# A change to a kernel

A Trainium2 kernel in raw Bass. Each change is traced through the code before it is run; then its result is given, and at the end why.

## The inputs

From the reference program:

~~~python
D_MODEL = 2048
BATCH = 1
SEQ = 256
DEPTH = 1
CHUNK = 64
D_MIX = D_MODEL
N_GROUPS = 4
GROUP_W = D_MIX // N_GROUPS
HEAD_DIM = 64
A_HEADS = GROUP_W // HEAD_DIM
A_HEAD_DIM = HEAD_DIM
A_LORA_W = 64
A_LORA_A = 64
A_LORA_G = 128
A_GN_EPS = A_HEAD_DIM * 1e-5
B_HEADS = GROUP_W // HEAD_DIM
B_HEAD_DIM = HEAD_DIM
IDX_HEADS = 4
IDX_DIM = 64
TOPK_MAX = 256
Q_BLOCK = 128
C_HEADS = GROUP_W // HEAD_DIM
C_HEAD_DIM = HEAD_DIM
LEFT_CHUNKS = 8
REL_CLIP = 256
D_HEADS = GROUP_W // HEAD_DIM
D_KEY_DIM = HEAD_DIM // 2
D_VAL_DIM = HEAD_DIM
RET_GN_EPS = 1e-5
D_FF = 256 * ((8 * D_MODEL // 3 + 255) // 256)
CONV_W = 3
LN_EPS = 1e-5
DEEPNORM_ALPHA = (2 * DEPTH) ** 0.25
DEEPNORM_BETA = (8 * DEPTH) ** -0.25
A_SPLITS = (GROUP_W, GROUP_W, GROUP_W, A_LORA_W, A_LORA_A, A_LORA_G)
B_SPLITS = (GROUP_W, B_HEAD_DIM, B_HEAD_DIM, IDX_HEADS * IDX_DIM, IDX_DIM, IDX_HEADS)
C_SPLITS = (GROUP_W, GROUP_W, GROUP_W)
A_COLS = sum(A_SPLITS)
B_COLS = sum(B_SPLITS)
def setup_inputs(seed: int = 0) -> dict:
    key = jax.random.key(seed)
    ks = iter(jax.random.split(key, 32))
    nrm = lambda shape, scale: jax.random.normal(next(ks), shape, F32) * scale
    L = DEPTH
    return {
        'x': nrm((BATCH, SEQ, D_MODEL), 1.0),
        'c': nrm((BATCH, D_MODEL), 1.0),
        'w_mod': nrm((L, D_MODEL, 6 * D_MODEL), 0.2 * D_MODEL ** -0.5),
        'b_mod': nrm((L, 6 * D_MODEL), 0.01),
        'w_in': nrm((L, D_MODEL, N_IN), D_MODEL ** -0.5),
        'rwkv_mu': jax.random.uniform(next(ks), (L, A_COLS), F32),
        'rwkv_w0': jax.random.uniform(next(ks), (L, GROUP_W), F32, -6.0, 1.0),
        'rwkv_w2': nrm((L, A_LORA_W, GROUP_W), 0.1 * A_LORA_W ** -0.5),
        'rwkv_a0': nrm((L, GROUP_W), 0.1),
        'rwkv_a2': nrm((L, A_LORA_A, GROUP_W), 0.1 * A_LORA_A ** -0.5),
        'rwkv_g2': nrm((L, A_LORA_G, GROUP_W), A_LORA_G ** -0.5),
        'rwkv_kk': 0.85 + nrm((L, GROUP_W), 0.05),
        'rwkv_ka': 1.0 + nrm((L, GROUP_W), 0.05),
        'rwkv_rk': nrm((L, A_HEADS, A_HEAD_DIM), 0.1),
        'rwkv_ln_g': 1.0 + nrm((L, GROUP_W), 0.02),
        'rwkv_ln_b': nrm((L, GROUP_W), 0.02),
        'chunk_rel_bias': nrm((L, C_HEADS, 2 * REL_CLIP + 1), 0.1),
        'w_out': nrm((L, D_MIX, D_MODEL), DEEPNORM_BETA * D_MIX ** -0.5),
        'ln1_g': 1.0 + nrm((L, D_MODEL), 0.02),
        'ln1_b': nrm((L, D_MODEL), 0.02),
        'w_up': nrm((L, D_MODEL, 2 * D_FF), D_MODEL ** -0.5),
        'conv_w': nrm((L, CONV_W, D_FF), CONV_W ** -0.5),
        'conv_b': nrm((L, D_FF), 0.02),
        'w_down': nrm((L, D_FF, D_MODEL), DEEPNORM_BETA * D_FF ** -0.5),
        'ln2_g': 1.0 + nrm((L, D_MODEL), 0.02),
        'ln2_b': nrm((L, D_MODEL), 0.02),
    }
def setup_inputs(seed=0):
    import zlib
    import numpy as np
    out = dict(_drawn_inputs(seed))
    spreads = {}
    factors = {'b_mod': 3.5,
     'rwkv_w2': 8.0,
     'rwkv_a0': 8.0,
     'rwkv_a2': 8.0,
     'rwkv_kk': 8.0,
     'rwkv_ka': 7.767,
     'rwkv_ln_g': 25.128,
     'rwkv_ln_b': 26.469,
     'chunk_rel_bias': 41.836,
     'ln1_g': 2.714,
     'ln1_b': 2.771,
     'conv_b': 8.0,
     'ln2_g': 22.997,
     'ln2_b': 22.07}
    for name, (base, spread) in spreads.items():
        noise = np.random.default_rng([zlib.crc32(name.encode()), seed]).standard_normal(out[name].shape)
        drawn = base * np.exp(spread * noise) if base else spread * noise
        out[name] = jnp.asarray(drawn.astype(out[name].dtype))
    for name, factor in factors.items():
        out[name] = (out[name] * factor).astype(out[name].dtype)
    return out
~~~

## The kernel

This version passes the check below. Parts that the changes do not touch are left out, as marked.

~~~python
import concourse.bass as bass
from concourse import mybir
from contextlib import ExitStack
D, T, P = 2048, 256, 128
KT = D // P
CHUNK, HD = 64, 64
GW = 512
HEADS = GW // HD
D_FF = 256 * ((8 * D // 3 + 255) // 256)
FT = D_FF // P
A_COLS, B_COLS, C_COLS, D_COLS = 3 * GW + 256, GW + 2 * HD + 4 * 64 + 64 + 4, 3 * GW, 2 * 256 + 2 * GW
B0, C0, D0 = A_COLS, A_COLS + B_COLS, A_COLS + B_COLS + C_COLS
# ... lines 13 to 18 left out
RING = 4
AHEAD = 3
N_IN_BLOCKS, N_OUT_BLOCKS, N_UP, N_DOWN_BLOCKS = 12, 4, D_FF // 512, 4
CH_IN = KT // 2
CH_DOWN = FT // 2
N0_OUT = N_IN_BLOCKS * CH_IN
N0_UP = N0_OUT + N_OUT_BLOCKS * CH_IN
N0_DOWN = N0_UP + 2 * N_UP * CH_IN
N_ALL = N0_DOWN + N_DOWN_BLOCKS * CH_DOWN
# ... lines 28 to 34 stand in the diff
N_EVAC_IN = [4, 4, 4, 1, 2, 2, 2, 2, 2, 2, 2, 2]
LEVELS = 6
CB = dict(ident=0, level=128, level0t=128 + 7 * 128, su=128 + 8 * 128, iu=128 + 9 * 128,
          ret=128 + 10 * 128, slope=128 + 13 * 128, dist=128 + 21 * 128, band=128 + 24 * 128)
CB_W = 128 + 27 * 128
PR = dict(mu=0, w0=14, a0=18, kk=22, ka=26, rk=30, conv_b=34, conv2=34 + FT,
          conv0=128, conv1=128 + FT, ln1_g=128 + 2 * FT, ln1_b=128 + 2 * FT + 16)
# ... lines 42 to 44 left out
RW_DVE = ["ar", "inv0"] + [f"{s}{l}" for l in range(1, LEVELS + 1) for s in ("x", "d")] + ["gf", "state"]
# ... lines 46 to 50 left out
K_BLOCK, R_BLOCK, V_BLOCK, QI_BLOCK, LORA = 0, 1, 2, 3, "lora"
A_TILES = {K_BLOCK: 4, LORA: 12, R_BLOCK: 0, V_BLOCK: 8}
def chunk_at(n):
# ... lines 54 to 57 left out
    if n < 4 * CH_IN:
        return QI_BLOCK, 4 * (n - GROUPS * GROUP_CHUNKS), 4
    b, j = divmod(n, CH_IN)
    return b, 2 * j, 2
DONE_IN = {23: K_BLOCK, 24: LORA, 26: R_BLOCK, 28: V_BLOCK, 32: QI_BLOCK} | \
          {CH_IN * (b + 1): b for b in range(4, N_IN_BLOCKS)}
DONE_AT = {b: n for n, b in DONE_IN.items()}
MIXED = {K_BLOCK: 0, LORA: 4, R_BLOCK: 6, V_BLOCK: 10}
EARLY = [11, 15]
# ... lines 67 to 94 left out
def mod_turns():
    turns, part, q = {}, 4, 4 * KT + MODS_BESIDE_H
    for k in range(2 * N_IN_BLOCKS * CH_IN):
# ... lines 98 to 103 left out
    assert part == 8 and q == MODS_IN, (part, q)
# ... lines 105 to 107 left out
def encoder_layer(nc, x, c, w_mod, b_mod, w_in, rwkv_mu, rwkv_w0, rwkv_w2, rwkv_a0, rwkv_a2, rwkv_g2,
# ... lines 109 to 111 left out
    ALU, ACT, AX = mybir.AluOpType, mybir.ActivationFunctionType, mybir.AxisListType
    ds = bass.ds
    base = (nc.sbuf_base + 63) // 64 * 64
    def sb(name, shape, off_kb, dt=f32):
        return nc.alloc_sbuf_tensor_at(name, shape, dt, offset=base + int(off_kb * 1024))
# ... lines 117 to 124 stand in the diff
    FLO = sb("FLO", [P, FT, T], 80 + FT, f32r)
    MODR = sb("MODR", [P, RING, MOD_W], 80)
    ACC = sb("ACC", [P, 2, MOD_W], 96)
    PA = sb("PA", [P, 14, T], 104)
    DQK, DV, DG = sb("DQK", [P, 4, T], 104), sb("DV", [P, 2, GW], 108), sb("DG", [P, 2, GW], 112)
# ... lines 130 to 150 left out
    STD, BIA = sb("STD", [P, 2, 384], 157.25), sb("BIA", [P, HEADS, T], 160.25)
    X0, X1 = sb("X0", [P, 2, D], 176), sb("X1", [P, 2, D], 176)
    YG = [sb(f"Y{g}", [P, 2, GW], 176 + 4 * i) for i, g in enumerate("ABCD")]
    YA, YD = YG[0], YG[3]
    XT, HTMP = sb("XT", [P, KT, T], 120), sb("HTMP", [P, 4, T], 172)
# ... lines 156 to 162 stand in the diff
    CBT = sb("CBT", [P, CB_W], 200.75, bf16)
    PROW = sb("PROW", [P, 3, P], 172)
    GF, SF = sb("GF", [P, 4, T], 194), sb("SF", [P, 4, T], 201)
    def cf(name, n=128):
        return CFT[:, CF[name]:CF[name] + n]
# ... lines 168 to 175 left out
    OMU, CC = SM[:, 0:14], SM[:, 16:32]
# ... lines 177 to 181 left out
    CCOL, CC4 = SM[:, 204:220], SM[:, 184:188]
    BST, MV = SM[:, 56:104], SM[:, 104:112]
    SCG, SHB, CONV = SM[:, 120:136], SM[:, 136:152], SM[:, 152:168]
    with ExitStack() as ctx:
        def sem(name):
            return ctx.enter_context(nc.semaphore(name))
        G = [ctx.enter_context(nc.psum_tensor(f"G{i}", [P, 512], f32)) for i in range(4)]
        M = [ctx.enter_context(nc.psum_tensor(f"M{i}", [P, 512], f32)) for i in range(4)]
        raw_in = [sem(f"raw_in{i}") for i in range(RING)]
        mod_in = [sem(f"mod_in{i}") for i in range(RING)]
        hi_done, lo_done = sem("hi_done"), sem("lo_done")
        w_used = sem("w_used")
        evac = [sem("evac_even"), sem("evac_odd")]
        mod_done, mod_sum, mod_col = sem("mod_done"), sem("mod_sum"), sem("mod_col")
        c_in, cf_in, x_in, prow_in = sem("c_in"), sem("cf_in"), sem("x_in"), sem("prow_in")
        late_in, lnp_in, ln2_in, bias_in = sem("late_in"), sem("lnp_in"), sem("ln2_in"), sem("bias_in")
        pcol_pe, pcol_done, silu_c = sem("pcol_pe"), sem("pcol_done"), sem("silu_c")
        xt_pe, xt_act = sem("xt_pe"), sem("xt_act")
        h_new, h_hi, h_lo = sem("h_new"), sem("h_hi"), sem("h_lo")
        mixed, gates = sem("mixed"), sem("gates")
        kn_sq, kn_pe, kn_sqrt = sem("kn_sq"), sem("kn_pe"), sem("kn_sqrt")
        rw_pe, rw_act, rw_dve = sem("rw_pe"), sem("rw_act"), sem("rw_dve")
        lora_pe, prep_dve, prep_act = sem("lora_pe"), sem("prep_dve"), sem("prep_act")
        lnab_in = sem("lnab_in")
        centred, squared, var_sum, std_done = sem("centred"), sem("squared"), sem("var_sum"), sem("std_done")
        a_gate, a_done = sem("a_gate"), sem("a_done")
        ix_pe, ix_act, ix_dve, sel_done = sem("ix_pe"), sem("ix_act"), sem("ix_dve"), sem("sel_done")
        at_s, at_max, at_exp, at_turn, at_pt, at_pv, at_y = (sem("at_" + n) for n in
                                                            ("s", "max", "exp", "turn", "pt", "pv", "y"))
        ret_s, ret_m, ret_pv, ret_y, d_done = (sem("ret_" + n) for n in ("s", "m", "pv", "y", "done"))
        y_pe, y_hi, y_lo = sem("y_pe"), sem("y_hi"), sem("y_lo")
        gb_dve, gb_pe, gb_act = sem("gb_dve"), sem("gb_pe"), sem("gb_act")
# ... lines 214 to 219 stand in the diff
        EV = []
        for b in range(N_IN_BLOCKS):
# ... lines 222 to 228 stand in the diff
        RAW_SHIFT = raw_count(N0_OUT) - 16 * (N0_OUT // RING + 1)
        def pair(b):
            if b == V_BLOCK:
                return M[0], M[1]
            return (M[2],) if b == LORA else (G[2 * (b % 2)], G[2 * (b % 2) + 1])
        def out_pair(b):
            return G[2 * (b % 2)], G[2 * (b % 2) + 1]
# ... lines 236 to 245 left out
        def _(sp):
# ... lines 247 to 253 left out
            for g, name, src, n in [
                    (0, "mu", r128(rwkv_mu), 14), (0, "w0", r128(rwkv_w0), 4), (0, "a0", r128(rwkv_a0), 4),
                    (0, "kk", r128(rwkv_kk), 4), (0, "ka", r128(rwkv_ka), 4),
                    (0, "rk", rwkv_rk.rearrange("a (j h) d -> (a j) (h d)", h=2), 4),
                    (0, "conv_b", r128(conv_b), FT), (0, "conv2", cw(2), FT), (1, "conv0", cw(0), FT),
                    (1, "conv1", cw(1), FT), (1, "ln1_g", r128(ln1_g), KT), (1, "ln1_b", r128(ln1_b), KT)]:
# ... lines 260 to 264 left out
            cols = {K_BLOCK: [(GW, GW)], LORA: [(3 * GW, 256)], R_BLOCK: [(0, GW)], V_BLOCK: [(2 * GW, GW)],
# ... lines 266 to 272 left out
            for n in range(N0_OUT):
                b, kt, kts = chunk_at(n)
                if n == 0:
                    sp.wait_ge(mod_done, 10)
# ... lines 277 to 285 left out
                if n >= RING:
                    sp.wait_ge(lo_done, n - RING + 1)
# ... lines 288 to 295 left out
            with sp.Fori(0, N_OUT_BLOCKS) as b:
                for j in range(CH_IN):
                    sp.wait_ge(lo_done, b * CH_IN + (N0_OUT + j - RING + 1))
                    sp.dma_start(RAW[:, j % RING, :, :], wo[:, 2 * j:2 * j + 2, ds(b * 512, 512)])\
                      .then_inc(raw_in[j % RING], 16)
            with sp.Fori(0, N_UP) as i:
                for j in range(2 * CH_IN):
                    half, jj = divmod(j, CH_IN)
                    sp.wait_ge(lo_done, i * (2 * CH_IN) + (N0_UP + j - RING + 1))
# ... lines 305 to 307 left out
            for b in range(N_DOWN_BLOCKS):
                for j in range(CH_DOWN):
                    n = N0_DOWN + b * CH_DOWN + j
                    sp.wait_ge(lo_done, n - RING + 1)
                    sp.dma_start(RAW[:, n % RING, :, :], wd[:, 2 * j:2 * j + 2, b * 512:(b + 1) * 512])\
                      .then_inc(raw_in[n % RING], 16)
                if b == 0:
                    sp.wait_ge(w_used, N0_DOWN)
# ... lines 316 to 318 left out
            for n in range(4):
                t, cols = 1 - n // 2, slice(n % 2 * (D // 2), (n % 2 + 1) * (D // 2))
                sp.wait_ge(out_ready[t], n % 2 + 1)
                sp.dma_start(ov[:, t, cols], X1[:, t, cols]).then_inc(out_sent, 16)
            sp.wait_ge(out_sent, 64)
        @block.gpsimd
        def _(pool):
            pool.memset(CU[:, :, 0:1], 0.0).then_inc(zeroed, 1)
            pool.memset(EPS[:, 0:1], LN_EPS).then_inc(zeroed, 1)
            wm = w_mod[0].rearrange("(p t) n -> p t n", t=KT)
            wm6 = w_mod[0].rearrange("(p t) (s n) -> p t s n", t=KT, s=6)
            for q in range(4 * KT):
                m, t = divmod(q, KT)
                if q >= RING:
                    pool.wait_ge(mod_done, q - RING + 1)
                pool.dma_start(MODR[:, t % RING, :].rearrange("p (s n) -> p s n", s=2),
                               wm6[:, t, 0:2, m * 512:(m + 1) * 512]).then_inc(mod_in[t % RING], 16)
            def parts(first, last):
                with pool.Fori(first, last) as m:
                    for t in range(KT):
                        pool.wait_ge(mod_done, m * KT + (t - RING + 1))
                        pool.dma_start(MODR[:, t % RING, :], wm[:, t, ds(m * MOD_W, MOD_W)])\
                            .then_inc(mod_in[t % RING], 16)
# ... lines 342 to 348 stand in the diff
            pool.dma_start(LN1G[:, :], ln1_g[0, :].partition_broadcast(P)).then_inc(lnp_in, 16)
# ... lines 350 to 363 stand in the diff
                        .then_inc(x1_done, 1)
            for n, c0 in enumerate(range(0, D, 512)):
                for t in range(2):
# ... lines 367 to 375 stand in the diff
                pool.tensor_tensor(X1[:, 1, cols], X1[:, 1, cols], LN2B[:, cols], ALU.add).then_inc(out_ready[1], 1)
        @block.scalar
        def _(act):
            def split_hi(n):
# ... lines 380 to 383 left out
                if n >= RING:
                    act.wait_ge(w_used, n - RING + 1)
                if n // CH_IN == 5:
                    for dst, src in dup_views(WHI, s):
                        ins = act.activation(dst, src, ACT.Copy)
                    ins.then_inc(hi_done, 1)
                else:
                    act.activation(WHI[:, s, :, :], RAW[:, s, :, :], ACT.Copy).then_inc(hi_done, 1)
            def split_hi_at(s, groups, n):
                act.wait_ge(raw_in[s], groups * 16 + (RAW_SHIFT + 16))
                act.wait_ge(w_used, n + (1 - RING))
                act.activation(WHI[:, s, :, :], RAW[:, s, :, :], ACT.Copy).then_inc(hi_done, 1)
            act.wait_ge(c_in, 16)
            act.activation(CSG, CCOL, ACT.Sigmoid).then_inc(silu_c, 1)
            for g, (dst, n) in enumerate([(PCOL[:, 0:122], 122), (PCOL[:, 128:248], 120), (BMC[:, :], 96)]):
                act.wait_ge(pcol_pe, g + 1)
                act.activation(dst, M[g][:, 0:n], ACT.Copy).then_inc(pcol_done, 1)
            for r in range(8):
                act.wait_ge(xt_pe, r + 1)
                act.activation(XT[:, 2 * r:2 * r + 2, :], G[r % 4][:, :], ACT.Copy).then_inc(xt_act, 1)
            for n in range(AHEAD):
                split_hi(n)
            for kt in range(KT):
# ... lines 407 to 410 left out
                act.activation(HHI[:, kt, :], HTMP[:, kt % 4, :], ACT.Copy).then_inc(h_hi, 1)
            def evac_in(b):
                act.wait_ge(w_used, DONE_AT[b])
                banks = pair(b)
                if b in A_TILES:
                    for i in range(2 * len(banks)):
                        j = A_TILES[b] + i
                        act.activation(PA[:, j, :], banks[i // 2][:, (i % 2) * T:(i % 2) * T + T],
                                       ACT.Copy, scale=OMU[:, j:j + 1]).then_inc(mixed, 1)
                    return
                e = evac[b % 2]
                if b == QI_BLOCK:
                    act.activation(BQI[:, :, :], banks[0][:, :], ACT.Copy).then_inc(e, 1)
# ... lines 424 to 427 left out
                elif b == 5:
                    act.activation(BK[:, :, :], banks[0][:, :], ACT.Copy).then_inc(e, 1)
                    act.activation(BVW[:, :, :], banks[1][:, 0:256].rearrange("p (t n) -> p t n", t=2)[:, :, 0:68],
                                   ACT.Copy).then_inc(e, 1)
                elif b == 7:
                    for i in range(2):
                        act.activation(CK[:, 2 * i:2 * i + 2, :], banks[i][:, :], ACT.Copy).then_inc(e, 1)
                elif b in (8, 10):
                    for i in range(2):
                        act.activation((CV if b == 8 else DV)[:, i, :], banks[i][:, :], ACT.Copy).then_inc(e, 1)
                elif b == 11:
                    for i in range(2):
                        act.activation(DG[:, i, :], banks[i][:, :], ACT.Sigmoid).then_inc(gates, 1)
            def setup(what):
# ... lines 442 to 451 left out
                elif what == "squares":
                    act.wait_ge(evac[0], EV[K_BLOCK])
# ... lines 454 to 517 left out
            def attention(g, h):
# ... lines 519 to 528 left out
                if 1 <= h <= HEADS:
# ... lines 530 to 533 left out
                    act.activation(PTB[:, i % 2, :], M[2][:, 0:384], ACT.Copy).then_inc(at_pt, 1)
            def retention(a):
                if a == 4:
                    act.wait_ge(ret_pv, HEADS)
                    for t in range(2):
                        act.activation(YD[:, t, :], M[2 + t][:, :], ACT.Copy).then_inc(ret_y, 1)
# ... lines 540 to 570 left out
            def y_tiles(rs):
                for r in rs:
                    act.wait_ge(y_pe, r + 1)
                    act.activation(HHI[:, 2 * r:2 * r + 2, :], M[r % 4][:, :], ACT.Copy).then_inc(y_hi, 1)
# ... lines 575 to 583 left out
            for nb in range(4):
                act.wait_ge(gb_pe, nb + 1)
                act.activation(GB1[:, nb * 512:(nb + 1) * 512], M[nb][:, :], ACT.Copy).then_inc(gb_act, 1)
            for n in range(N0_OUT + 6, N0_UP):
# ... lines 588 to 592 left out
            for kt in range(KT):
                act.wait_ge(h_new, KT + kt + 1)
                act.activation(HHI[:, kt, :], HTMP[:, kt % 4, :], ACT.Copy).then_inc(h_hi, 1)
                if kt in EARLY:
                    split_hi(N0_UP + AHEAD + EARLY.index(kt))
            def up_block(i, early=0):
                for j in range(2 * CH_IN):
                    if j >= early:
                        split_hi_at((j + AHEAD) % RING, i * (2 * CH_IN // RING) + (N0_UP + j + AHEAD) // RING,
# ... lines 602 to 623 stand in the diff
                        act.activation(GB2[:, nb * 512:(nb + 1) * 512], M[nb][:, :], ACT.Copy).then_inc(gb_act, 1)
            for t in range(2):
                act.wait_ge(ln_var, 3 + t)
                act.activation(MV[:, 4 * t + 2:4 * t + 3], MV[:, 4 * t + 1:4 * t + 2], ACT.Sqrt,
                               bias=EPS[:, 0:1]).then_inc(ln_std, 1)
        @block.vector
        def _(dve):
            own = [0, None]
            def mark(ins):
                own[0] += 1
                return ins.then_inc(dve_own, 1)
            def settle():
                dve.wait_ge(dve_own, own[0] if own[1] is None else own[1] + own[0])
            def split_lo(n):
# ... lines 638 to 641 left out
                if n // CH_IN == 5:
                    for (dst, src), (h, _) in zip(dup_views(WLO, s), dup_views(WHI, s)):
                        ins = dve.tensor_tensor(dst, src, h.bitcast(f32), ALU.subtract)
                    ins.then_inc(lo_done, 1)
                else:
                    dve.tensor_tensor(WLO[:, s, :, :], RAW[:, s, :, :], WHI[:, s, :, :].bitcast(f32),
                                          ALU.subtract).then_inc(lo_done, 1)
            def split_lo_at(s, n):
                dve.wait_ge(hi_done, n + 1)
                dve.tensor_tensor(WLO[:, s, :, :], RAW[:, s, :, :], WHI[:, s, :, :].bitcast(f32),
                                  ALU.subtract).then_inc(lo_done, 1)
            def mod_add(m, t):
                q = m * KT + t
                dve.wait_ge(mod_in[t % RING], 16 * (q // RING + 1))
# ... lines 656 to 660 left out
                else:
                    dve.wait_ge(mod_done, q)
                    ins = dve.scalar_tensor_tensor(a, w, ck, a, ALU.mult, ALU.add)
                ins.then_inc(mod_done, 1)
            def mod_cols(m):
                dve.wait_ge(mod_sum, m + 1)
                if m < GROUPS:
                    two = lambda a: a[:, 0:32].rearrange("p (s k) -> p s k", s=2)[:, :, 4 * m:4 * m + 4]
                    dve.tensor_tensor(two(MC), M[3][:, 0:8].rearrange("p (s k) -> p s k", s=2), two(BMC), ALU.add)\
                       .then_inc(mod_col, 1)
                    return
                at = slice(8 * m, 8 * m + 8)
                dve.tensor_tensor(MC[:, at], M[3][:, 0:8], BMC[:, at], ALU.add)\
                   .then_inc(mod_col, 1)
# ... lines 675 to 690 left out
            def h_new_tile(kt):
                if kt >= 4:
                    dve.wait_ge(h_lo, kt - 3)
                dve.tensor_scalar(HTMP[:, kt % 4, :], XT[:, kt, :], MC[:, SC1 + kt:SC1 + kt + 1],
                                  MC[:, SH1 + kt:SH1 + kt + 1], ALU.mult, ALU.add).then_inc(h_new, 1)
            for g in range(GROUPS):
                mod_add(g + 1, 0)
                mod_cols(g)
                dve.wait_ge(mod_col, g + 1)
# ... lines 700 to 716 left out
            def evac_in(b):
                e, banks = evac_lora if b == LORA else evac[b % 2], pair(b)
# ... lines 719 to 756 left out
                mark(dve.scalar_tensor_tensor(KKN[:, :], k, pc("kk", u), RN[:, u, :], ALU.mult, ALU.mult))
# ... lines 758 to 771 left out
            def rwkv(u, stage):
# ... lines 773 to 818 left out
                elif stage == "gram2":
                    pe()
                    for h in range(2):
                        gf = M[h][:, :].rearrange("p (c w n) -> p c w n", c=2, w=2)
# ... lines 823 to 915 left out
            def attention(g, h):
# ... lines 917 to 923 left out
                if h in (5, 9):
# ... lines 925 to 928 left out
                    rec, sums = (a.rearrange("p (t h) -> p t h", t=2)[:, :, h0:h0 + 4]
# ... lines 930 to 949 left out
            def gate_rows(col, dgm, nbs=range(4)):
                for nb in nbs:
                    dve.tensor_tensor(dgm[:, nb, :].rearrange("p (a n) -> p a n", a=4),
                                      IDENT.unsqueeze(1).broadcast_to((P, 4, P)),
                                      bc(MC[:, col + 4 * nb:col + 4 * nb + 4], (P, 4, P)), ALU.mult)\
                       .then_inc(gb_dve, 1)
            q = 4 * KT + MODS_BESIDE_H
            turns, last_turn = mod_turns(), None
            for n in range(FIRST_CHUNKS, N0_OUT):
                for half in range(2):
# ... lines 960 to 988 left out
                    if kind == "attention" and 13 <= a < 17:
                        dve.wait_ge(mod_col, 6)
                        gate_rows(GT1, DGM1, [a - 13])
# ... lines 992 to 998 left out
            def two_parts(col):
                dve.wait_ge(mod_sum, col // 8 + 2)
                dve.tensor_tensor(MC[:, col:col + 16], M[3][:, 0:16], BMC[:, col:col + 16], ALU.add)\
                   .then_inc(mod_col, 2)
# ... lines 1003 to 1011 stand in the diff
            settle()
            dve.wait_ge(evac[1], EV[11])
            dve.tensor_tensor(YD[:, :, :], YD[:, :, :], DG[:, :, :], ALU.mult).then_inc(d_done, 1)
            y_tiles((4, 5))
            for b in range(N_OUT_BLOCKS):
                for j in range(CH_IN):
                    split_lo(N0_OUT + b * CH_IN + j + AHEAD)
                    if b == 0 and j == 3:
                        y_tiles((6, 7))
                dve.wait_ge(w_used, N0_OUT + (b + 1) * CH_IN)
# ... lines 1022 to 1024 left out
                for t in range(2):
                    mark(dve.tensor_tensor(ZT1[:, :], G[2 * (b % 2) + t][:, :], GB1[:, at], ALU.mult))
                    settle()
                    mark(dve.scalar_tensor_tensor(X1[:, t, at], XR[:, t, at], ALPHA, ZT1[:, :], ALU.mult, ALU.add))
                    settle()
                    dve.bn_stats(BST[:, t * 24 + b * 6:t * 24 + b * 6 + 6], X1[:, t, at]).then_inc(evac[b % 2], 1)
            def layer_stats(t):
                dve.bn_aggr(MV[:, 4 * t:4 * t + 2], BST[:, 24 * t:24 * t + 24]).then_inc(ln_var, 1)
            def normalise(t, cols):
                return dve.tensor_scalar(X1[:, t, cols], X1[:, t, cols], MV[:, 4 * t:4 * t + 1],
                                         MV[:, 4 * t + 3:4 * t + 4], ALU.subtract, ALU.mult)
            dve.wait_ge(evac[0], EV1[0])
            dve.wait_ge(evac[1], EV1[1])
            for t in range(2):
                layer_stats(t)
            two_parts(SC2)
            dve.wait_ge(mod_col, MOD_PARTS - 2)
            mark(dve.tensor_tensor(SCG, PCOL[:, PR["ln1_g"]:PR["ln1_g"] + KT], MC[:, SC2:SC2 + KT], ALU.mult))
            mark(dve.tensor_tensor(SHB, PCOL[:, PR["ln1_b"]:PR["ln1_b"] + KT], MC[:, SC2:SC2 + KT], ALU.mult))
            settle()
            mark(dve.tensor_tensor(SHB, SHB, MC[:, SH2:SH2 + KT], ALU.add))
# ... lines 1046 to 1048 left out
            settle()
# ... lines 1050 to 1052 left out
            for kt in range(KT):
# ... lines 1054 to 1057 left out
                dve.tensor_scalar(HTMP[:, kt % 4, :], M[kt // 2 % 4][:, (kt % 2) * T:(kt % 2) * T + T],
                                  SCG[:, kt:kt + 1], SHB[:, kt:kt + 1], ALU.mult, ALU.add).then_inc(h_new, 1)
                if kt >= 2:
                    h_split(kt - 2, KT)
                if kt in EARLY:
# ... lines 1063 to 1130 stand in the diff
            for b in range(N_DOWN_BLOCKS):
                for j in range(CH_DOWN):
                    n = N0_DOWN + b * CH_DOWN + j
                    split_lo(n + AHEAD)
                at = slice(b * 512, (b + 1) * 512)
                dve.wait_ge(w_used, N0_DOWN + (b + 1) * CH_DOWN)
                for t in range(2):
                    mark(dve.tensor_tensor(ZT2[:, :], G[2 * (b % 2) + t][:, :], GB2[:, at], ALU.mult))
                    settle()
                    mark(dve.scalar_tensor_tensor(X1[:, t, at], X1[:, t, at], ALPHA, ZT2[:, :], ALU.mult, ALU.add))
                    settle()
                    mark(dve.bn_stats(BST[:, t * 24 + b * 6:t * 24 + b * 6 + 6], X1[:, t, at])) if b >= 2 else \
                        dve.bn_stats(BST[:, t * 24 + b * 6:t * 24 + b * 6 + 6], X1[:, t, at]).then_inc(evac[b % 2], 1)
            settle()
            dve.wait_ge(evac[1], EV2[1] + 2)
            dve.wait_ge(evac[0], EV2[0] + 2)
# ... lines 1147 to 1152 left out
            for t in (1, 0):
                for n in range(2):
                    x1 = X1[:, t, halves[n]]
                    mark(dve.scalar_tensor_tensor(x1, x1, mean(t), LN2G[:, halves[n]], ALU.subtract, ALU.mult))
# ... lines 1157 to 1167 left out
        def _(pe):
            def mm(out_, l, r, start=False, stop=False):
                return pe.matmul(out_, l, r, start=start, stop=stop, skip_group_check=True)
            def fm(s, kk, kt, banks, start, stop, tiles=4, wide=lambda w, s: w[:, s, :, :]):
                for i in range(tiles):
                    o = banks[i // 2][:, (i % 2) * T:(i % 2) * T + T]
                    wh, wl = (wide(w, s)[:, kk, i * P:(i + 1) * P] for w in (WHI, WLO))
                    mm(o, wh, HHI[:, kt, :], start=start and i % 2 == 0)
                    mm(o, wh, HLO[:, kt, :])
                    ins = mm(o, wl, HHI[:, kt, :], stop=stop)
                return ins
            def tm(s, kk, kt, banks, start, stop, ahi=None, alo=None):
                ahi, alo = (HHI, HLO) if ahi is None else (ahi, alo)
                for t in range(2):
                    lh, ll = (a[:, kt, t * P:(t + 1) * P] for a in (ahi, alo))
                    mm(banks[t][:, :], lh, WHI[:, s, kk, :], start=start)
                    mm(banks[t][:, :], lh, WLO[:, s, kk, :])
                    ins = mm(banks[t][:, :], ll, WHI[:, s, kk, :], stop=stop)
                return ins
            def mod_reduce(m, acc=ACC, at=0):
                for q in range(8):
                    ins = mm(M[3][:, at + q:at + q + 1], acc[:, m % 2, q * P:(q + 1) * P], ONES[:, 0:1],
                             start=True, stop=True)
                ins.then_inc(mod_sum, 1)
# ... lines 1192 to 1203 left out
            def first_parts(ms):
                for m in ms:
                    pe.wait_ge(mod_done, (m + 1) * KT)
# ... lines 1207 to 1209 left out
            def w_in_half(n, half):
                b, kt, kts = chunk_at(n)
                s, banks = n % RING, pair(b)
# ... lines 1213 to 1226 left out
                kk = half
                kt += kk
                first, last = kt == 0, kt == KT - 1
# ... lines 1230 to 1371 left out
            def attention(g, h):
                q_, k_ = (CQ, CK) if g == 0 else (BQ, BK)
                if h < HEADS:
# ... lines 1375 to 1382 left out
                    o, rh, kk = M[h % 2], rows[h % 2], (0 if g == 1 else h // 2)
# ... lines 1384 to 1439 left out
            for n in range(N0_OUT):
                if n <= FIRST_CHUNKS and n % GROUP_CHUNKS == 0:
                    first_parts((n // GROUP_CHUNKS,))
                for half in range(2):
                    w_in_half(n, half)
                    if (n, half) in turns:
# ... lines 1446 to 1448 left out
                        pe.wait_ge(mod_done, (m + 1) * KT)
                        pe.wait_ge(mod_col, m)
# ... lines 1451 to 1468 left out
            def gate_rows(dgm, done, banks):
                for nb in range(4):
                    pe.wait_ge(gb_dve, done + nb + 1)
                    mm(banks[nb][:, :], ONES, dgm[:, nb, :], start=True, stop=True).then_inc(gb_pe, 1)
            def y_tiles(rs):
                for r in rs:
                    if r >= 4:
                        pe.wait_ge(y_lo, r - 3)
# ... lines 1477 to 1481 left out
            def w_out_chunks(b, js):
                for j in js:
                    if j == 0:
                        pe.wait_ge(evac[b % 2], EV0[b % 2] + 2 * (b // 2))
                    if b == 0:
                        pe.wait_ge(y_lo, j + 1)
                    pe.wait_ge(lo_done, N0_OUT + b * CH_IN + j + 1)
                    for kk in range(2):
                        kt = 2 * j + kk
                        ins = tm(j % RING, kk, kt, out_pair(b), kt == 0, kt == KT - 1)
                    ins.then_inc(w_used, 1)
# ... lines 1493 to 1499 left out
            pe.wait_ge(y_lo, 8)
            gate_rows(DGM1, 0, M)
            w_out_chunks(0, (6, 7))
            for b in range(1, N_OUT_BLOCKS):
                w_out_chunks(b, range(CH_IN))
            pe.wait_ge(mod_done, MODS_IN)
            pe.wait_ge(gb_act, 4)
            for m in (8, 9):
                mod_reduce(m, at=8 * (m % 2))
            pe.wait_ge(mod_col, 10)
            for r in range(8):
                pe.wait_ge(zn_done, 2 + 2 * (r // 4))
                if r >= 4:
                    pe.wait_ge(h_new, KT + 2 * (r - 3))
                for q in range(4):
# ... lines 1515 to 1555 stand in the diff
def _constants():
    import numpy as np
    p = np.arange(P)
    eye = np.eye(P)
    f = np.zeros((P, CF_W))
# ... lines 1561 to 1604 left out
~~~

## The check

Each version is built for the chip and then run in the instruction-level simulator with its race detector on. The run must end, and the outputs must be finite and agree with the reference within bounds. A version can fail by a data race, a semaphore race, a deadlock, NaN or inf, wrong values, a read of memory that it has not written, or a refusal by the build. The simulator fills memory that was never written with NaN and refuses most reads of bytes that still belong to an earlier tile.

## Change 1, to the kernel above

~~~diff
--- before.py
+++ after.py
@@ -28,7 +28,7 @@
 MOD_W = 1024
 MOD_PARTS = 6 * D // MOD_W
 MODS_IN = (MOD_PARTS - 2) * KT
-UP_MODS = 4
+UP_MODS = 8
 SH1, SC1, GT1, SH2, SC2, GT2 = (16 * i for i in range(6))
 CF = dict(ident=0, ones=128, heads2=256, flip=384, decay=512)
 CF_W = 512 + 1024
@@ -117,8 +117,8 @@
     RAW = sb("RAW", [P, RING, 2, 512], 0)
     WHI = sb("WHI", [P, RING, 2, 512], 16, f32r)
     WLO = sb("WLO", [P, RING, 2, 512], 32, f32r)
-    HHI = sb("HHI", [P, KT, T], 48, f32r)
-    HLO = sb("HLO", [P, KT, T], 64, f32r)
+    HH = sb("HH", [P, KT, 2, T], 48, f32r)
+    HHI, HLO = HH[:, :, 0, :], HH[:, :, 1, :]
     LN2G, LN2B = sb("LN2G", [P, D], 48), sb("LN2B", [P, D], 56)
     GB2, DGM2, ZT2 = sb("GB2", [P, D], 64), sb("DGM2", [P, 4, 512], 168), sb("ZT2", [P, 512], 76)
     FHI = sb("FHI", [P, FT, T], 80, f32r)
@@ -156,7 +156,7 @@
     XR, GB1 = sb("XR", [P, 2, D], 104), sb("GB1", [P, D], 120)
     DGM1, ZT1 = sb("DGM1", [P, 4, 512], 128), sb("ZT1", [P, 512], 136)
     LN1G, LN1B = sb("LN1G", [P, D], 80), sb("LN1B", [P, D], 88)
-    ACC2, MODR2 = sb("ACC2", [P, 2, MOD_W], 160), sb("MODR2", [P, RING, MOD_W], 144)
+    ACC2, MODR2 = sb("ACC2", [P, 2, MOD_W], 168), sb("MODR2", [P, 2, MOD_W], 160)
     CFT = sb("CFT", [P, CF_W], 192)
     PCOL, BMC, MC = sb("PCOL", [P, 256], 198), sb("BMC", [P, 96], 199), sb("MC", [P, 96], 199.5)
     SM = sb("SM", [P, 224], 199.875)
@@ -214,6 +214,7 @@
         ln_var, ln_std, zn_done, zn_pe = sem("ln_var"), sem("ln_std"), sem("zn_done"), sem("zn_pe")
         x1_done = sem("x1_done")
         conv_cp, g_pre, g_sig = sem("conv_cp"), sem("g_pre"), sem("g_sig")
+        conv_done, f_new, g_new, b_cp = sem("conv_done"), sem("f_new"), sem("g_new"), sem("b_cp")
         f_hi, f_lo = sem("f_hi"), sem("f_lo")
         out_ready, out_sent, scaled = [sem("out_ready0"), sem("out_ready1")], sem("out_sent"), sem("scaled")
         dve_own, zeroed, evac_lora, rw_flip = sem("dve_own"), sem("zeroed"), sem("evac_lora"), sem("rw_flip")
@@ -222,7 +223,7 @@
             EV.append(N_EVAC_IN[b] + (EV[b - 2] if b >= 2 else 0))
         EV0 = EV[-2:]
         EV1 = [EV0[0] + 4, EV0[1] + 4]
-        EV2 = [EV1[0] + 4 * N_UP, EV1[1] + 2 * N_UP]
+        EV2 = [EV1[0] + 4 * N_UP, EV1[1] + 4 * N_UP]
         def raw_count(n):
             double = sum(1 for m in range(n % RING, n + 1, RING) if m // CH_IN == 5)
             return 16 * (n // RING + 1 + double)
@@ -342,7 +343,6 @@
             parts(4, MOD_PARTS - 2)
             pool.wait_ge(d_done, 1)
             pool.wait_ge(mod_done, MODS_IN)
-            pool.memset(ACC2[:, :, :], 0.0).then_inc(zeroed, 1)
             xv = x.rearrange("a (t p) d -> (a p) t d", p=P)
             for t in range(2):
                 pool.dma_start(XR[:, t, :], xv[:, t, :]).then_inc(lnp_in, 16)
@@ -350,14 +350,15 @@
             pool.dma_start(LN1B[:, :], ln1_b[0, :].partition_broadcast(P)).then_inc(lnp_in, 16)
             def last_parts(i, ks):
                 for k in ks:
-                    pool.wait_ge(mod_done, i * 8 + (MODS_IN + k - RING + 1))
-                    row, m = i * 4 + k // 2, MOD_PARTS - 2 + k % 2
-                    pool.dma_start(MODR2[:, k % RING:k % RING + 1, :], wm[:, ds(row, 1), m * MOD_W:(m + 1) * MOD_W])\
-                        .then_inc(mod_in[k % RING], 16)
-            last_parts(0, range(RING))
+                    pool.wait_ge(mod_done, i * 4 + (MODS_IN + k - 1))
+                    row, m = i * 2 + k // 2, MOD_PARTS - 2 + k % 2
+                    pool.dma_start(MODR2[:, k % 2:k % 2 + 1, :], wm[:, ds(row, 1), m * MOD_W:(m + 1) * MOD_W])\
+                        .then_inc(mod_in[k % 2], 16)
+            last_parts(0, range(2))
             pool.wait_ge(zn_pe, 8)
             pool.wait_ge(zn_done, 4)
             pool.wait_ge(h_lo, 2 * KT)
+            pool.memset(ACC2[:, :, :], 0.0).then_inc(zeroed, 1)
             for c0 in range(0, D, 512):
                 for t in range(2):
                     pool.tensor_tensor(X1[:, t, c0:c0 + 512], X1[:, t, c0:c0 + 512], LN1G[:, c0:c0 + 512], ALU.mult)\
@@ -367,9 +368,9 @@
                     pool.wait_ge(x1_done, 2 * n + t + 1)
                     pool.tensor_tensor(X1[:, t, c0:c0 + 512], X1[:, t, c0:c0 + 512], LN1B[:, c0:c0 + 512], ALU.add)\
                         .then_inc(x1_done, 1)
-            last_parts(0, range(RING, 8))
+            last_parts(0, range(2, 4))
             with pool.Fori(1, UP_MODS) as i:
-                last_parts(i, range(8))
+                last_parts(i, range(4))
             for n in range(2):
                 cols = slice(n * (D // 2), (n + 1) * (D // 2))
                 pool.wait_ge(scaled, n + 1)
@@ -602,22 +603,31 @@
                                     i * (2 * CH_IN) + (N0_UP + j + AHEAD))
                     if j == CH_IN - 1:
                         act.wait_ge(w_used, i * (2 * CH_IN) + (N0_UP + CH_IN))
+                        if early == 0:
+                            act.wait_ge(f_new, i)
+                        for k in range(4):
+                            act.activation(SF[:, k, :], G[k][:, T:2 * T], ACT.Copy).then_inc(b_cp, 1)
                         act.wait_ge(conv_cp, i + 1)
                         for k in range(4):
-                            act.activation(GF[:, k, :], G[k // 2][:, (k % 2) * T:(k % 2) * T + T], ACT.Identity,
+                            act.wait_ge(evac[0], i * 4 + (EV1[0] + k + 1))
+                            act.activation(GF[:, k, :], SF[:, k, :], ACT.Identity,
                                            scale=CONV[:, 4 + k:5 + k], bias=CONV[:, k:k + 1]).then_inc(g_pre, 1)
-                        act.wait_ge(evac[0], i * 4 + (EV1[0] + 4))
+                        act.wait_ge(conv_done, i * 4 + 4)
                         act.activation(SF[:, :, :], GF[:, :, :], ACT.Sigmoid).then_inc(g_sig, 1)
                     if j == 2 * CH_IN - 1:
+                        act.wait_ge(w_used, i * (2 * CH_IN) + (N0_UP + 2 * CH_IN))
+                        act.wait_ge(g_new, i + 1)
+                        for k in range(4):
+                            act.activation(SF[:, k, :], M[k][:, T:2 * T], ACT.Copy).then_inc(b_cp, 1)
                         act.wait_ge(x1_done, 16)
-                        act.wait_ge(evac[1], i * 2 + (EV1[1] + 2))
+                        act.wait_ge(f_new, i + 1)
                         act.activation(FHI[:, ds(i * 4, 4), :], GF[:, :, :], ACT.Copy).then_inc(f_hi, 1)
             up_block(0, len(EARLY))
             with act.Fori(1, N_UP) as i:
                 up_block(i)
             for n in range(N0_DOWN, N_ALL):
                 split_hi(n + AHEAD)
-                if n == N0_DOWN:
+                if n == N0_DOWN + 1:
                     act.wait_ge(gb_pe, 8)
                     act.wait_ge(w_used, N0_DOWN)
                     for nb in range(4):
@@ -1003,9 +1013,9 @@
             def y_tiles(rs):
                 for r in rs:
                     dve.wait_ge(y_hi, r + 1)
-                    dve.tensor_tensor(HLO[:, 2 * r:2 * r + 2, :].rearrange("p k n -> p (k n)"), M[r % 4][:, :],
-                                      HHI[:, 2 * r:2 * r + 2, :].bitcast(f32).rearrange("p k n -> p (k n)"),
-                                      ALU.subtract).then_inc(y_lo, 1)
+                    dve.tensor_tensor(HLO[:, 2 * r:2 * r + 2, :],
+                                      M[r % 4][:, :].rearrange("p (k n) -> p k n", k=2),
+                                      HHI[:, 2 * r:2 * r + 2, :].bitcast(f32), ALU.subtract).then_inc(y_lo, 1)
             y_tiles(range(4))
             norm_d(2)
             evac_in(N_IN_BLOCKS - 1)
@@ -1063,68 +1073,71 @@
                     split_lo(N0_UP + AHEAD + EARLY.index(kt))
             h_split(KT - 2, KT)
             h_split(KT - 1, KT)
-            OWN_UP = 5
+            OWN_UP = 4
             n_own = own[0]
-            def up_block(i, mods, early=0):
+            def up_block(i, mods, early=0, cols=False):
                 own[0], own[1] = n_own, i * OWN_UP
                 for j in range(2 * CH_IN):
                     if j >= early:
                         split_lo_at((j + AHEAD) % RING, i * (2 * CH_IN) + (N0_UP + j + AHEAD))
-                    if mods and j % 2:
-                        k = j // 2
-                        dve.wait_ge(mod_in[k % RING], i * 32 + (16 * MODS_IN // RING + 16 * (k // RING + 1) - 32))
+                    if mods and j % 4 == 3:
+                        k = j // 4
+                        dve.wait_ge(mod_in[k % 2], i * 32 + (16 * MODS_IN // RING + 16 * (k // 2 + 1) - 32))
                         dve.wait_ge(conv_cp, i + 1)
-                        dve.wait_ge(mod_done, i * 8 + (MODS_IN + k - 9))
+                        dve.wait_ge(mod_done, i * 4 + (MODS_IN + k - 5))
                         a = ACC2[:, k % 2, :]
-                        dve.scalar_tensor_tensor(a, MODR2[:, k % RING, :], CC4[:, k // 2:k // 2 + 1], a,
+                        dve.scalar_tensor_tensor(a, MODR2[:, k % 2, :], CC4[:, k // 2:k // 2 + 1], a,
                                                  ALU.mult, ALU.add).then_inc(mod_done, 1)
+                    if cols and j == CH_IN - 2:
+                        two_parts(GT2)
                     if j == 0:
                         if mods:
-                            dve.wait_ge(mod_done, i * 8 + (MODS_IN - 8))
-                            dve.tensor_copy(CC4, CC[:, ds(i * 4 - 4, 4)])
-                        dve.wait_ge(evac[0], i * 4 + EV1[0])
+                            dve.wait_ge(mod_done, i * 4 + (MODS_IN - 4))
+                            dve.tensor_copy(CC4[:, 0:2], CC[:, ds(i * 2 - 2, 2)])
+                        if early == 0:
+                            dve.wait_ge(conv_done, i * 4)
                         for k, name in enumerate(("conv_b", "conv2", "conv1", "conv0")):
                             ins = dve.tensor_copy(CONV[:, 4 * k:4 * k + 4], PCOL[:, ds(i * 4 + PR[name], 4)])
                         ins.then_inc(conv_cp, 1)
                     if j == CH_IN - 1:
+                        for k in range(4):
+                            dve.wait_ge(b_cp, i * 8 + (k + 1))
+                            dve.tensor_tensor(SF[:, k, :], G[k][:, 0:T], SF[:, k, :], ALU.add)\
+                               .then_inc(evac[0], 1)
                         dve.wait_ge(conv_cp, i + 1)
                         for k in range(4):
-                            g = G[k // 2][:, (k % 2) * T:(k % 2) * T + T]
-                            dve.wait_ge(g_pre, i * 4 + (2 * (k // 2) + 2))
-                            mark(dve.scalar_tensor_tensor(GF[:, k, 1:T], g[:, 0:T - 1], CONV[:, 8 + k:9 + k],
+                            dve.wait_ge(g_pre, i * 4 + (k + 1))
+                            mark(dve.scalar_tensor_tensor(GF[:, k, 1:T], SF[:, k, 0:T - 1], CONV[:, 8 + k:9 + k],
                                                           GF[:, k, 1:T], ALU.mult, ALU.add))
                         settle()
                         for k in range(4):
-                            g = G[k // 2][:, (k % 2) * T:(k % 2) * T + T]
-                            dve.scalar_tensor_tensor(GF[:, k, 2:T], g[:, 0:T - 2], CONV[:, 12 + k:13 + k],
-                                                     GF[:, k, 2:T], ALU.mult, ALU.add).then_inc(evac[0], 1)
+                            dve.scalar_tensor_tensor(GF[:, k, 2:T], SF[:, k, 0:T - 2], CONV[:, 12 + k:13 + k],
+                                                     GF[:, k, 2:T], ALU.mult, ALU.add).then_inc(conv_done, 1)
                     if j == 2 * CH_IN - 1:
-                        dve.wait_ge(evac[0], i * 4 + (EV1[0] + 4))
+                        dve.wait_ge(conv_done, i * 4 + 4)
                         dve.wait_ge(g_sig, i + 1)
-                        gf, sf = GF[:, :, :].rearrange("p k n -> p (k n)"), SF[:, :, :].rearrange("p k n -> p (k n)")
-                        mark(dve.tensor_tensor(gf, gf, sf, ALU.mult))
-                        settle()
-                        dve.wait_ge(w_used, i * (2 * CH_IN) + (N0_UP + 2 * CH_IN))
-                        for k in range(2):
-                            dve.tensor_tensor(gf[:, 512 * k:512 * k + 512], G[2 + k][:, :],
-                                              gf[:, 512 * k:512 * k + 512], ALU.mult).then_inc(evac[1], 1)
-                        dve.wait_ge(evac[1], i * 2 + (EV1[1] + 2))
+                        dve.tensor_tensor(GF[:, :, :], GF[:, :, :], SF[:, :, :], ALU.mult).then_inc(g_new, 1)
+                        for k in range(4):
+                            dve.wait_ge(b_cp, i * 8 + (k + 5))
+                            dve.tensor_tensor(SF[:, k, :], M[k][:, 0:T], SF[:, k, :], ALU.add)\
+                               .then_inc(evac[1], 1)
+                        dve.wait_ge(evac[1], i * 4 + (EV1[1] + 4))
+                        dve.wait_ge(g_new, i + 1)
+                        dve.tensor_tensor(GF[:, :, :], GF[:, :, :], SF[:, :, :], ALU.mult).then_inc(f_new, 1)
+                        dve.wait_ge(f_new, i + 1)
                         dve.wait_ge(f_hi, i + 1)
                         dve.tensor_tensor(FLO[:, ds(i * 4, 4), :], GF[:, :, :], FHI[:, ds(i * 4, 4), :].bitcast(f32),
                                           ALU.subtract).then_inc(f_lo, 1)
                 assert own[0] - n_own == OWN_UP, own[0] - n_own
+            up_block(0, False, len(EARLY))
             dve.wait_ge(zeroed, 3)
-            up_block(0, False, len(EARLY))
             with dve.Fori(1, UP_MODS + 1) as i:
                 up_block(i, True)
-            own[0], own[1] = n_own + OWN_UP * (UP_MODS + 1), None
-            up_block(UP_MODS + 1, False)
+            up_block(UP_MODS + 1, False, cols=True)
             own[0], own[1] = n_own + OWN_UP * (UP_MODS + 2), None
-            two_parts(GT2)
             dve.wait_ge(mod_col, MOD_PARTS)
             gate_rows(GT2, DGM2)
-            with dve.Fori(UP_MODS + 2, N_UP) as i:
-                up_block(i, False)
+            up_block(UP_MODS + 2, False)
             own[0], own[1] = n_own + OWN_UP * N_UP, None
             dve.wait_ge(gb_act, 8)
             dve.wait_ge(x1_done, 16)
@@ -1515,41 +1528,50 @@
                     kt, t = 2 * r + q // 2, q % 2
                     ins = pe.transpose(M[r % 4][:, q * P:(q + 1) * P], X1[:, t, kt * P:(kt + 1) * P], IDENT)
                 ins.then_inc(zn_pe, 1)
-            def up_block(i, first=False):
+            def fm_pairs(s, kk, kt, banks, start, stop):
+                for i in range(4):
+                    wh, wl = (w[:, s, kk, i * P:(i + 1) * P] for w in (WHI, WLO))
+                    mm(banks[i][:, :], wh, HH[:, kt, :, :], start=start)
+                    ins = mm(banks[i][:, 0:T], wl, HHI[:, kt, :], stop=stop)
+                return ins
+            def up_block(i, first=False, sums=False):
                 for half in range(2):
-                    pe.wait_ge(evac[half], i * (4, 2)[half] + EV1[half])
+                    pe.wait_ge(evac[half], i * 4 + EV1[half])
                     for j in range(CH_IN):
                         if first:
                             pe.wait_ge(h_lo, KT + 2 * j + 2 if half == 0 else 2 * KT)
                         pe.wait_ge(lo_done, i * (2 * CH_IN) + (N0_UP + half * CH_IN + j + 1))
                         for kk in range(2):
                             kt = 2 * j + kk
-                            ins = fm(j % RING, kk, kt, out_pair(half), kt == 0, kt == KT - 1)
+                            ins = fm_pairs(j % RING, kk, kt, (G, M)[half], kt == 0, kt == KT - 1)
                         ins.then_inc(w_used, 1)
+                        if sums and half == 0 and j == CH_IN // 2:
+                            pe.wait_ge(mod_done, MOD_PARTS * KT)
+                            pe.wait_ge(evac[1], i * 4 + EV1[1])
+                            for m in (MOD_PARTS - 2, MOD_PARTS - 1):
+                                mod_reduce(m, ACC2, 8 * (m % 2))
+                    if sums and half == 0:
+                        pe.wait_ge(mod_col, MOD_PARTS)
             up_block(0, True)
-            with pe.Fori(1, UP_MODS + 2) as i:
+            with pe.Fori(1, UP_MODS + 1) as i:
                 up_block(i)
-            pe.wait_ge(mod_done, MOD_PARTS * KT)
-            for m in (MOD_PARTS - 2, MOD_PARTS - 1):
-                mod_reduce(m, ACC2, 8 * (m % 2))
+            up_block(UP_MODS + 1, sums=True)
             up_block(UP_MODS + 2)
-            pe.wait_ge(mod_col, MOD_PARTS)
-            gate_rows(DGM2, 4, M)
-            with pe.Fori(UP_MODS + 3, N_UP) as i:
-                up_block(i)
             pe.wait_ge(f_lo, N_UP - 1)
-            with pe.Fori(0, N_DOWN_BLOCKS // 2) as i:
-                for bb in range(2):
-                    pe.wait_ge(evac[bb], i * 2 + EV2[bb])
-                    for j in range(CH_DOWN):
-                        n = bb * CH_DOWN + j
-                        pe.wait_ge(lo_done, i * (2 * CH_DOWN) + (N0_DOWN + n + 1))
-                        if bb == 0 and 2 * j + 2 > FT - 4:
-                            pe.wait_ge(f_lo, N_UP)
-                        for kk in range(2):
-                            kt = 2 * j + kk
-                            ins = tm(n % RING, kk, kt, out_pair(bb), kt == 0, kt == FT - 1, FHI, FLO)
-                        ins.then_inc(w_used, 1)
+            for b in range(N_DOWN_BLOCKS):
+                pe.wait_ge(evac[b % 2], b // 2 * 2 + EV2[b % 2])
+                for j in range(CH_DOWN):
+                    n = N0_DOWN + b * CH_DOWN + j
+                    pe.wait_ge(lo_done, n + 1)
+                    if b == 0 and 2 * j + 2 > FT - 4:
+                        pe.wait_ge(f_lo, N_UP)
+                    for kk in range(2):
+                        kt = 2 * j + kk
+                        ins = tm(n % RING, kk, kt, out_pair(b), kt == 0, kt == FT - 1, FHI, FLO)
+                    ins.then_inc(w_used, 1)
+                    if b == 0 and j == 2:
+                        pe.wait_ge(evac[1], EV2[1])
+                        gate_rows(DGM2, 4, M)
 _INS = ['x', 'c', 'w_mod', 'b_mod', 'w_in', 'rwkv_mu', 'rwkv_w0', 'rwkv_w2', 'rwkv_a0', 'rwkv_a2', 'rwkv_g2',
         'rwkv_kk', 'rwkv_ka', 'rwkv_rk', 'rwkv_ln_g', 'rwkv_ln_b', 'chunk_rel_bias', 'w_out', 'ln1_g', 'ln1_b',
         'w_up', 'conv_w', 'conv_b', 'w_down', 'ln2_g', 'ln2_b']
~~~

### Trace

1. The diff, hunk by hunk.
- `UP_MODS` goes 4→8.
- `HH [P,KT,2,T]` at 48 replaces HHI/HLO, which become views of it.
- ACC2 moves 160→168. MODR2 becomes 2 slots at 160.
- New semaphores are conv_done, f_new, g_new and b_cp. EV2[1] uses 4·N_UP.
- Pool: the ACC2 memset moves after `h_lo`; last_parts makes 4 loads per i over 2 slots.
- Scalar: it copies columns T:2T of G/M into SF; the gate bias reads SF; GB2 is copied at N0_DOWN+1.
- Vector: y_tiles is reshaped, sums go into SF, OWN_UP is 4, mods run at j%4==3, and `two_parts(GT2)` sits inside block 9.
- PE: fm_pairs uses one bank per tile (G for half 0, M for half 1), mod_reduce sits inside block 9, and the gate rows sit in the down loop.

2. Space. HH takes 16·2·256·4 = 32 KiB, 48..80, the old pair's range. D_FF = 5632, so FT = 44 and N_UP = 11. FHI is 80..124 and FLO 124..168. MODR2 at 160..168 lies on FLO rows 36..43, which `FLO[:, ds(i * 4, 4), :]` writes at i = 9 and 10. MODR2 is last read in block 8 by Vector, before those writes, and each of its loads was awaited through mod_in. Closed.

3. Does MODR2's first load meet a live tenant? BIA is at 160.25..168.25. The old ACC2 memset wrote 160..168 after `pool.wait_ge(d_done, 1)` and `wait_ge(mod_done, MODS_IN)`. The new loads into the same bytes follow the same two waits.

4. ACC2 at 168..176 lies on HTMP (172..176) and DGM2 (168..176). The memset now follows `pool.wait_ge(h_lo, 2 * KT)`. The last h_lo comes from a Vector instruction reading HTMP and HHI, which needed h_hi, so both readers of HTMP are finished. DGM2 is written after `dve.wait_ge(mod_col, MOD_PARTS)`, which follows mod_sum 12, so PE has read ACC2. The first accumulate is in block 1, after `dve.wait_ge(zeroed, 3)`; the pool's three memsets supply the 3. Pool's waits before the memset need nothing from block 1, so there is no cycle.

5. Mod counts. MODS_IN = 160, and each mod_in stands at 640. For i=1, k=0, Vector waits 32+640+16−32 = 656, the first new load of slot 0; k=2 waits 672; i=2, k=0 waits 688. The pool's load k waits 4i+160+k−1. For i=0, k=2 that is 161, slot 0 consumed once; for i=1, k=0 it is 163, meaning k=2 of the previous group is consumed. So two loads never share a semaphore in flight. The accumulate waits 4i+155+k: i=1, k=2 gives 161, the previous use of ACC2[0]. The last is i=8, k=3, bringing mod_done to 192 = MOD_PARTS·KT. Rows are i·2+k//2, 0..15, and CC4 takes CC[2i−2..2i−1], which match. CC4's rewrite waits 4i+156, all earlier adds; its first read waits on conv_cp, incremented by a later Vector instruction.

6. PE sums. `mm(banks[i][:, :], wh, HH[:, kt, :, :], start=start)` puts wh·HHI in columns 0:256 and wh·HLO in 256:512; the second matmul adds wl·HHI on 0:256. Adding the halves gives the old three products. Does `start` clear a neighbour's sum? Each tile has its own bank and only kt=0 has start, so no. The stop covers only 0:T, but the Trainium skill (PSUM) states that last_mm has no observable effect, and skip_group_check is set. The output is 512 fp32, exactly one bank. The moving operand has two free dims (2,256) for a 512-wide output: equal counts and contiguous, with no printed rule against it; a small builder risk remains.

7. Bank reuse. EV0 = [16,13], EV1 = [20,17], EV2 = [64,61]. Block 0 half 0 writes G2/G3 after waiting only evac[0] for banks. Is the reader on evac[1] ordered? PE also waits h_lo, which Vector increments after `dve.wait_ge(evac[1], EV1[1])`. M in block 0 half 1 follows h_lo 32, after every Vector read of M. Later, half 0 waits 20+4i and half 1 17+4i. These are increments of the Vector adds, each of which waited for Scalar's b_cp copy of that bank, so both readers are covered.

8. Bank collisions under the PSUM rule of the Trainium skill. Scalar reads G[k], then increments b_cp; Vector reads G[k] after `b_cp >= i*8+k+1` while Scalar is on G[k+1]. PE is on M during G's evacuation and on G during M's. Distinct banks throughout.

9. SF and GF, block i. Scalar writes SF after f_new ≥ i, the previous block's last SF read. Vector adds in place (evac[0] = 20+4i+k+1), then Scalar reads SF into GF. Was FLO's read of the old GF finished? Scalar waits conv_cp i+1, incremented by a later Vector instruction. Vector's taps wait g_pre i*4+k+1; the four marks are settled, then conv_done rises by 4. Sigmoid into SF waits conv_done 4i+4, after the last tap reads SF. g_new guards Scalar's rewrite of SF from M; b_cp 8i+5..8 guards Vector's adds; evac[1] 21+4i and g_new guard the final product; f_new and f_hi guard FHI and FLO. CONV's rewrite waits conv_done 4i, which follows Scalar's g_pre reads.

10. dve_own. There are four marks per block, OWN_UP=4. Block 9 sets own[1]=36, and the later value is n_own+40, then n_own+44 after block 10. The removed fifth mark is replaced by g_new.

11. Could block 9 deadlock? PE, after chunk 4, waits mod_done 192 (supplied in block 8) and evac[1] 53 (supplied in block 8). It needed only lo_done of chunk 4. Vector at j=6 waits mod_sum 12, then raises mod_col to 12; PE waits for that before writing M in half 1, so M[3] is safe from overwriting. M[3] columns 0..15 match BMC[80:96].

12. Could the down phase deadlock? Vector waits `gb_act, 8` before its down splits, with lo_done = N0_DOWN+3 (block 10, j=15: N0_UP+178 = N0_DOWN+2). PE needs exactly N0_DOWN+3 through j=2, then waits evac[1] 61 and gb_dve 8, both supplied earlier. Scalar at N0_DOWN+1 first splits chunk N0_DOWN+4, needing w_used N0_DOWN+1 (PE chunk 0) and a load needing lo_done N0_DOWN+1. Then gb_pe 8 arrives, GB2 is written and Vector resumes. Exactly tight, and it closes. GB2's bytes 64..72 are HH's, whose last read is before w_used N0_DOWN, awaited. Down blocks wait 64, 61, 66, 63; each of the first two Vector evacuations gives 2.

13. Views. y_tiles rearranges M to [P,2,256] against strided HLO/HHI slices; the shapes agree. Scalar's copy into HHI has 512 elements on both sides, as with XT. The h_split lines are left out; their HHI/HLO names resolve to the new views.

14. Weighing. No printed line yields a race, cycle or wrong sum. The riskiest new access is PE's three chunks before GB2 in the down loop, closed by lo_done reaching N0_DOWN+3 in block 10; next is ACC2 over HTMP, closed by `pool.wait_ge(h_lo, 2 * KT)`. The residual risk is the builder's view of the 3-D moving operand and the omitted uses of HHI/HLO. The forecast is a pass.

Verdict before the run: it passes the check (chance of passing: 83 in 100).

### Result

The version passed the check. It also gave the right result on a Trainium2 chip.

## Why change 1 passed

A near version failed with a data race:

~~~text
RaceCondition: Single-core race (core 0)
WRITE(HTMP_118) without proper synchronization with prior op WRITE(ACC2_125) which is Pool instruction #167, but this WRITE is only synchronized with Pool instructions through #6.
Prior Instruction I-1025 :  PL Memset wait:S[mod_done]>=160 out=[dt.float32@ACC2_125_set:[[2048, 128], [1, 2048]]] mode=Const constant=0  update:S[zeroed]++1
[cut]
~~~

From that version to this one:

~~~diff
--- before.py
+++ after.py
@@ -344,5 +344,4 @@
             pool.wait_ge(d_done, 1)
             pool.wait_ge(mod_done, MODS_IN)
-            pool.memset(ACC2[:, :, :], 0.0).then_inc(zeroed, 1)
             xv = x.rearrange("a (t p) d -> (a p) t d", p=P)
             for t in range(2):
@@ -360,4 +359,5 @@
             pool.wait_ge(zn_done, 4)
             pool.wait_ge(h_lo, 2 * KT)
+            pool.memset(ACC2[:, :, :], 0.0).then_inc(zeroed, 1)
             for c0 in range(0, D, 512):
                 for t in range(2):
@@ -1130,6 +1130,6 @@
                                           ALU.subtract).then_inc(f_lo, 1)
                 assert own[0] - n_own == OWN_UP, own[0] - n_own
+            up_block(0, False, len(EARLY))
             dve.wait_ge(zeroed, 3)
-            up_block(0, False, len(EARLY))
             with dve.Fori(1, UP_MODS + 1) as i:
                 up_block(i, True)
~~~

The easiest break is the new place of `ACC2`. At offset 168 with 8 KiB it covers 168..176, and `HTMP` occupies 172..176. Vector still writes `HTMP` in the `KT` loop that raises `h_new`, before block 0. The passing version puts `pool.memset(ACC2[:, :, :], 0.0)` after `pool.wait_ge(h_lo, 2 * KT)`. By then the last `HTMP` tile has been written, copied by Scalar and split by Vector. Block 1 accumulates into `ACC2` only after `dve.wait_ge(zeroed, 3)`, the third of Pool's three memset increments.

The near version issued the memset right after `pool.wait_ge(mod_done, MODS_IN)`. Its message names the pair: a write of `HTMP` against the prior Pool memset of `ACC2`, instruction I-1025, with `wait:S[mod_done]>=160`. The `HTMP` write was ordered only with Pool instructions through #6, while the memset is #167. Its wait on `zeroed` stood just before block 0, so it could not order the `HTMP` writes of the earlier loop. Moving that wait behind `up_block(0, False, len(EARLY))` adds no protection for `HTMP`; the memset's move does.

The deciding rule, that overlapping writes by two engines need a semaphore order, comes from the message. The overlap comes from the offsets in the code. Before the change `ACC2` lay at 160..168, clear of `HTMP`, so the early memset was harmless to it.

The trace in hindsight. The forecast was right. Step 4 decided it: it found `ACC2` over `HTMP` and closed it with the `h_lo` wait, the very line the near version shows to be needed. Step 14 ranked this access second, behind the down-loop order. Steps 4 and 13 rested partly on the left-out `h_split` lines, and step 3 on waits carried over from the old memset of the same bytes. The simulator pass and the separate right result on the chip settle the open doubts of step 14: the moving operand `HH[:, kt, :, :]` is accepted, and the omitted uses of `HHI` and `HLO` work with the new views.

To carry over. When a buffer moves onto bytes that another buffer still uses, check that its first write, an early memset included, waits for the old tenant's last write and last read. A wait that only guards the new buffer's consumer does not do this.
